# A change to a kernel

A Trainium2 kernel in raw Bass. Each change is traced through the code before it is run; then its result is given, and at the end why.

## The inputs

From the reference program:

~~~python
D_MODEL = 1024
BATCH = 1
SEQ = 256
DEPTH = 2
DEC_BATCH = 8
DEC_SEQ = 4
PAST_LEN = 256
PAGE_SIZE = 128
HEAD_DIM = 64
BLK = 128
ROPE_THETA = 10000.0
LN_EPS = 1e-5
RMS_EPS = 1e-6
TINY = 1e-30
ALPHA = (2 * DEPTH) ** 0.25
BETA = (8 * DEPTH) ** -0.25
N_EVEN = (DEPTH + 1) // 2
N_ODD = DEPTH // 2
HG_HEADS = 8
HG_DK = 64
HG_DV = 64
HG_CHUNK = 64
NSA_HEADS = 8
NSA_KV_HEADS = 2
NSA_GROUP = NSA_HEADS // NSA_KV_HEADS
CMP_BLOCK = 32
SEL_BLOCK = 64
SEL_RATIO = SEL_BLOCK // CMP_BLOCK
SEL_TOPN = 8
SEL_FORCE = 1e4
NSA_WINDOW = 512
EVEN_SPLITS = (HG_HEADS * HG_DK, HG_HEADS * HG_DK, HG_HEADS * HG_DV, HG_HEADS * HG_DV,
               NSA_HEADS * HEAD_DIM, 2 * NSA_KV_HEADS * HEAD_DIM, 2 * NSA_KV_HEADS * HEAD_DIM,
               2 * NSA_KV_HEADS * HEAD_DIM, 3 * NSA_HEADS)
EVEN_IN = sum(EVEN_SPLITS)
EVEN_MIX = HG_HEADS * HG_DV + NSA_HEADS * HEAD_DIM
DIL_HEADS = 16
DIL_CONFIGS = ((128, 1), (512, 4), (2048, 16))
DIL_MAX_WINDOW = 2048
PEER_HEADS = 8
~~~

The reference program's inputs, by name, type and shape:

~~~text
x_prompt: float32 [1, 256, 1024]
x_sample: float32 [8, 4, 1024]
state_hgrn: float32 [1, 8, 8, 64, 64]
cache_cmp_kv: float32 [1, 20, 128, 2, 2, 64]
cache_slc_kv: float32 [1, 20, 128, 2, 2, 64]
cache_win_kv: float32 [1, 8, 256, 2, 2, 64]
cache_dil_kv: float32 [1, 8, 256, 2, 16, 64]
page_table: int32 [8, 2]
hg_gamma: float32 [3, 512]
even_w_in: float32 [1, 1024, 3352]
even_w_out: float32 [1, 1024, 1024]
hg_norm_g: float32 [1, 512]
nsa_cmp_pe: float32 [1, 32, 2, 64]
odd_w_in: float32 [1, 1024, 3072]
odd_w_out: float32 [1, 1024, 1024]
ln_mix_g: float32 [2, 1024]
ln_mix_b: float32 [2, 1024]
peer_w_q: float32 [2, 1024, 2048]
peer_sub_keys: float32 [2, 8, 2, 128, 128]
peer_u: float32 [2, 16384, 1024]
peer_v: float32 [2, 16384, 1024]
ln_ffn_g: float32 [2, 1024]
ln_ffn_b: float32 [2, 1024]
~~~

## The kernel

This version passes the check below. Parts that the changes do not touch are left out, as marked.

~~~python
from contextlib import ExitStack
import numpy as np
import concourse.bass as bass
from concourse import mybir
F32 = mybir.dt.float32
U32 = mybir.dt.uint32
I32 = mybir.dt.int32
ALU = mybir.AluOpType
ACT = mybir.ActivationFunctionType
AX = mybir.AxisListType.X
D = 1024
KC = D // 128
SEQ = 256
DEC_B, DEC_T = 8, 4
NS = DEC_B * DEC_T
# ... lines 16 to 18 left out
NTOK = SEQ + NS
ROWS = (128, 128, NS)
TILES = len(ROWS)
DEPTH = 2
ALPHA = float((2 * DEPTH) ** 0.25)
LN_EPS, RMS_EPS, TINY = 1e-5, 1e-6, 1e-30
HD = 64
SCALE = HD ** -0.5
HG = 8
KV, GR = 2, 4
# ... lines 29 to 32 left out
HP = HEADS // 2
DIL = ((128, 1), (512, 4), (2048, 16))
PH, PK, NK = 8, 16, 128
EXPERTS = NK * NK
SLOTS = PH * PK
RING = 8
GROUP = 2
# ... lines 40 to 42 left out
def shape_constants():
    half = HD // 2
# ... lines 45 to 68 left out
    tok = p % NS
# ... lines 70 to 86 left out
    at, cols = {}, []
# ... lines 88 to 103 left out
class Core:
    def __init__(self, nc, ctx):
        self.nc, self.ctx, self.serial, self.stage_sems = nc, ctx, 0, []
# ... lines 107 to 110 left out
        self.xT = self.sbuf("xT", [128, KC, NTOK])
        self.const = self.sbuf("const", list(CONST.shape))
        self.ps = ctx.enter_context(nc.psum_tensor("ps", [128, 8, 512], F32))
# ... lines 114 to 141 left out
    def sbuf(self, name, shape, dt=F32, ctx=None):
        self.serial += 1
        return (ctx or self.ctx).enter_context(self.nc.sbuf_tensor(f"{name}_{self.serial}", shape, dt))
# ... lines 145 to 151 left out
    def bank(self, b):
        return self.ps[:, b, :]
# ... lines 154 to 159 left out
SMP = slice(0, NS)
def cols(t):
    return slice(COL0[t], COL0[t] + ROWS[t])
# ... lines 163 to 190 left out
def alone(k, *stages, scalar=None, following=()):
    with k.nc.Block() as block:
        @block.tensor
        def _(pe):
            for stage in stages:
                for _ in stage.run("tensor", pe):
                    pass
        @block.vector
        def _(dve):
            for stage in stages:
                for _ in stage.run("vector", dve):
                    pass
        @block.scalar
        def _(act):
            for stage in scalar or stages:
                for _ in stage.run("scalar", act):
                    pass
        @block.gpsimd
        def _(pool):
            for stage in stages:
                if "gpsimd" in stage.parts:
                    stage.parts["gpsimd"](pool)
        @block.sync
        def _(sp):
            for part in ("early loads", "sync"):
                for stage in stages:
                    if part in stage.parts:
                        stage.parts[part](sp)
            for stage in following:
                stage.parts.pop("early loads")(sp)
ALL_BANKS = tuple(range(8))
SIDE_BANKS = tuple(range(2, 8))
def transposes(k, name, groups, banks=ALL_BANKS, loads=(), early=False):
    nc, nb = k.nc, len(banks)
    turned, v_out, s_out, loaded = [k.sem(name, n) for n in ("turned", "v_out", "s_out", "loaded")]
    ident = k.c("ident")
    stage = Stage(k, len(groups) + 1, 1.5)
    sizes = [(srcs[0].shape[0], int(np.prod(srcs[0].shape[1:]))) for srcs, _ in groups]
    outs = ((v_out, nc.vector.tensor_copy), (s_out, nc.scalar.copy))
    def out_view(i):
        (rows, width), (srcs, dst) = sizes[i], groups[i]
        flat = k.bank(banks[i % nb])[0:width, 0:rows * len(srcs)]
        if len(dst.shape) == 3:
            return flat.rearrange("p (a b) -> p a b", b=dst.shape[2])
        return flat
    @stage.on("early loads" if early else "sync")
    def _(sp):
        for dst, src in loads:
            sp.dma_start(dst, src).then_inc(loaded, 16)
    @stage.on("tensor")
    def _(pe):
        if loads:
            pe.wait_ge(loaded, 16 * len(loads))
        for i, (srcs, dst) in enumerate(groups):
            rows, width = sizes[i]
            j = i - nb
            if j >= 0:
                pe.wait_ge((v_out, s_out)[j % 2], j // 2 + 1)
            for n, src in enumerate(srcs):
                last = nc.tensor.transpose(k.bank(banks[i % nb])[0:width, n * rows:(n + 1) * rows], src, ident[0:rows, 0:rows])
            last.then_inc(turned, 1)
            yield
        yield
    def take_out(eng, side):
        done, copy = outs[side]
        yield
        for i in range(len(groups)):
            if i % 2 == side:
                eng.wait_ge(turned, i + 1)
                copy(groups[i][1], out_view(i)).then_inc(done, 1)
            yield
    stage.on("vector")(lambda dve: take_out(dve, 0))
    stage.on("scalar")(lambda act: take_out(act, 1))
    return stage
def transpose_x(k, name, tiles=(0, 1, 2), banks=ALL_BANKS):
    groups = []
    for t in tiles:
        for c in range(0, KC, 4):
            groups.append(([k.x[0:ROWS[t], t, (c + j) * 128:(c + j + 1) * 128] for j in range(4)],
                           k.xT[:, c:c + 4, cols(t)]))
    return transposes(k, name, groups, banks)
def project_rows(k, name, w, widths, out, wbuf, tiles=(0, 1, 2), banks=ALL_BANKS):
    nc, nb, slots = k.nc, len(banks), wbuf.shape[1]
    starts = [sum(widths[:i]) for i in range(len(widths))]
    w_v = w.rearrange("(c p) n -> p c n", p=128)
    landed = [k.sem(name, f"w_landed{i}") for i in range(slots)]
    half_done, product, v_out, s_out = [k.sem(name, n) for n in ("half_done", "product", "v_out", "s_out")]
    n_t = len(tiles)
    loads = [(j, half) for j in range(len(widths)) for half in range(2)]
    jobs = [(j, t) for j in range(len(widths)) for t in tiles]
    ticks = []
    for j in range(len(widths)):
        for half in range(2):
            for t in tiles:
                ticks += [[("multiply", j, half, t, sub)] for sub in range(2)]
# ... lines 286 to 288 left out
    def load(sp, i):
        j, half = loads[i]
        sp.dma_start(wbuf[:, i % slots, :, 0:widths[j]], w_v[:, 4 * half:4 * half + 4, starts[j]:starts[j] + widths[j]])\
          .then_inc(landed[i % slots], 16)
    @stage.on("early loads")
    def _(sp):
        for i in range(slots):
            load(sp, i)
    @stage.on("sync")
    def _(sp):
        for i in range(slots, len(loads)):
            sp.wait_ge(half_done, n_t * (i - slots + 1))
            load(sp, i)
    @stage.on("tensor")
    def _(pe):
        for tick in ticks:
            for what, *rest in tick:
                if what == "multiply":
                    j, half, t, sub = rest
                    i, load = jobs.index((j, t)), 2 * j + half
                    if sub == 0:
                        pe.wait_ge(landed[load % slots], 16 * (load // slots + 1))
                        if half == 0 and i >= nb:
                            pe.wait_ge((v_out, s_out)[(i - nb) % 2], (i - nb) // 2 + 1)
                    for c in (2 * sub, 2 * sub + 1):
                        last = nc.tensor.matmul(k.bank(banks[i % nb])[0:ROWS[t], 0:widths[j]], k.xT[:, 4 * half + c, cols(t)],
                                                wbuf[:, load % slots, c, 0:widths[j]],
                                                start=(half == 0 and c == 0), stop=(half == 1 and c == 3))
# ... lines 317 to 319 left out
    def take_out(eng, side, done, copy):
        for tick in ticks:
            for what, *rest in tick:
                if what == "leave" and rest[0] % 2 == side:
                    i = rest[0]
                    j, t = jobs[i]
                    eng.wait_ge(half_done, 2 * n_t * j + n_t + i % n_t + 1)
                    copy(out(j, t), k.bank(banks[i % nb])[0:ROWS[t], 0:widths[j]]).then_inc(done, 1)
            yield
# ... lines 329 to 338 stand in the diff
    n_cols, n_by = n // 128, len(by)
    stage = Stage(k, 2 * n_cols + 1, 0.7 + n_tok / 256)
    def load(sp, j):
        sp.dma_start(wbuf[:, j % slots, :, :], w_v[:, :, 256 * j:256 * (j + 1)]).then_inc(landed[j % slots], 16)
    @stage.on("early loads")
    def _(sp):
        for j in range(slots):
            load(sp, j)
    @stage.on("sync")
    def _(sp):
        for j in range(slots, n // 256):
            sp.wait_ge(product, 2 * (j - slots + 1))
            load(sp, j)
    @stage.on("tensor")
    def _(pe):
        for i in range(n_cols):
            j = i // 2
            if i % 2 == 0:
# ... lines 357 to 366 stand in the diff
        yield
    def take_out(eng, side, done, copy):
        for _ in range(2):
            yield
# ... lines 371 to 377 stand in the diff
    copies = {"vector": nc.vector.tensor_copy, "scalar": nc.scalar.copy}
    for side, engine in enumerate(by):
        stage.on(engine)(lambda eng, side=side, engine=engine: take_out(eng, side, outs[side], copies[engine]))
    return stage
def norm_first(k, z, stats, variance):
    nc, step = k.nc, k.dve_steps
    for h in range(2):
        step(nc.vector.bn_stats(stats[:, 6 * h:6 * h + 6], z[:, 512 * h:512 * (h + 1)]))
    step(nc.vector.bn_aggr(stats[:, 12:14], stats[:, 0:12]))
# ... lines 387 to 395 left out
def project_out_and_norm(k, name, catT, w_piece, gain, bias, w, gb, z, stats, tiles=(0, 1, 2), banks=ALL_BANKS):
    nc, slots = k.nc, w.shape[1]
    landed = [k.sem(name, f"w_landed{i}") for i in range(slots)]
    row_landed, used, variance, rooted = [k.sem(name, n) for n in ("rows_landed", "w_used", "variance", "rooted")]
    n_t, pieces = len(tiles), KC // 2
# ... lines 401 to 403 left out
    by_tile = slots >= pieces
    order = [(i, n) for n in range(n_t) for i in range(pieces)] if by_tile else [(i, n) for i in range(pieces) for n in range(n_t)]
    def bank(n, h):
        return k.bank(banks[2 * n + h])
    def load(sp, i):
        for dst, src in w_piece(i, w[:, i % slots]):
            sp.dma_start(dst, src).then_inc(landed[i % slots], 16)
    @stage.on("early loads")
    def _(sp):
        for i in range(slots):
            load(sp, i)
    @stage.on("sync")
    def _(sp):
        sp.dma_start(gb[:, 0, :], gain.partition_broadcast(128)).then_inc(row_landed, 16)
        sp.dma_start(gb[:, 1, :], bias.partition_broadcast(128)).then_inc(row_landed, 16)
        for i in range(slots, pieces):
            sp.wait_ge(used, i - slots + 1)
            load(sp, i)
    @stage.on("tensor")
    def _(pe):
        for i, n in order:
            t = tiles[n]
            if n == 0:
                pe.wait_ge(landed[i % slots], 16 * sum(per[j] for j in range(i % slots, i + 1, slots)))
            for h in range(2):
                for c in range(2):
                    last = nc.tensor.matmul(bank(n, h)[0:ROWS[t], :], catT[:, 2 * i + c, cols(t)],
                                            w[:, i % slots, c, 512 * h:512 * (h + 1)],
# ... lines 432 to 435 left out
        for _ in range(3 * n_t):
            yield
    @stage.on("vector")
    def _(dve):
        for _ in range(pieces * n_t * 2):
            yield
        dve.wait_ge(row_landed, 32)
        for n, t in enumerate(tiles):
            dve.wait_ge(used, pieces * (n + 1) if by_tile else pieces)
            r = ROWS[t]
            b = banks[2 * n]
# ... lines 447 to 456 left out
    def _(act):
        for _ in range(pieces * n_t * 2):
            yield
        for n, t in enumerate(tiles):
# ... lines 461 to 465 left out
def rotate(k, src, dst, tile_rows, heads, tmp):
    nc, step = k.nc, k.dve_steps
    t, r = tile_rows
    half = HD // 2
# ... lines 470 to 472 left out
    a, b, c, e = [tmp[0:r, i, 0:heads * half].rearrange("p (h d) -> p h d", d=half) for i in range(4)]
    nc.vector.tensor_tensor(a, s[:, :, 0:half], cos, ALU.mult)
    nc.vector.tensor_tensor(b, s[:, :, half:HD], sin, ALU.mult)
    nc.vector.tensor_tensor(c, s[:, :, 0:half], sin, ALU.mult)
    step(nc.vector.tensor_tensor(e, s[:, :, half:HD], cos, ALU.mult))
    nc.vector.tensor_tensor(d[:, :, 0:half], a, b, ALU.subtract)
    step(nc.vector.tensor_tensor(d[:, :, half:HD], c, e, ALU.add))
def attention(k, name, items, bufs, pairs=(0, 2), turn_banks=(4, 5)):
# ... lines 481 to 486 left out
    rounds = [(i, j) for i, it in enumerate(items) for j in range(len(it["parts"]))]
    rounds_of = {i: [r for r, (ii, _) in enumerate(rounds) if ii == i] for i in range(n_items)}
    leaving = [i for i, it in enumerate(items) if it["leave"]]
# ... lines 490 to 501 left out
    for i in range(n_items):
        ticks.append([("normalise", i)])
        scores(i + 2)
        ticks.append([("turn", rounds_of[i][0]), ("copy", rounds_of[i][0])])
        mask_and_exp(i + 2)
        for r in rounds_of[i]:
            count = len(items[i]["parts"][rounds[r][1]][2])
            for at in range(0, count, 8):
                ticks.append([("values", r, at, min(at + 8, count))])
                if at == 0 and r != rounds_of[i][-1]:
                    ticks[-1] = [("turn", r + 1), ("copy", r + 1)] + ticks[-1]
# ... lines 513 to 529 left out
    def _(pe):
# ... lines 531 to 537 left out
        def turn(r):
# ... lines 539 to 544 left out
            for g in range(it["groups"]):
                last = nc.tensor.transpose(k.bank(turn_banks[r % n_tb])[0:kn, g * 128:g * 128 + it["rows"]],
                                           view(i)[:, g, k0:k0 + kn], k.c("ident")[0:it["rows"], 0:it["rows"]])
            last.then_inc(turned, 1)
        def values(r, a, b):
            i, j = rounds[r]
            k0, kn, mms = items[i]["parts"][j]
            if a == 0:
                pe.wait_ge(copied, r + 1)
                before = sum(1 for n in leaving if n < i)
                if j == 0 and before:
                    pe.wait_ge(left, before)
            for out, lhsT, pick, start, stop in mms[a:b]:
                last = nc.tensor.matmul(out, lhsT, pick(probT[0:kn, r % 2, :]), start=start, stop=stop, skip_group_check=True)
# ... lines 559 to 611 left out
    def _(act):
# ... lines 613 to 619 left out
        def copy(r):
            i, j = rounds[r]
            it = items[i]
            kn, w = it["parts"][j][1], (it["groups"] - 1) * 128 + it["rows"]
            act.wait_ge(turned, r + 1)
            if r >= 2:
                act.wait_ge(summed, r - 1)
            nc.scalar.copy(probT[0:kn, r % 2, 0:w], k.bank(turn_banks[r % n_tb])[0:kn, 0:w]).then_inc(copied, 1)
# ... lines 628 to 635 left out
def attention_buffers(k, name, width, turned, ctx, items=3):
    return (k.sbuf(name + "_prob", [128, items, width], ctx=ctx), k.sbuf(name + "_probT", [128, 2, turned], ctx=ctx),
            k.sbuf(name + "_small", [128, 4, 3, 4], ctx=ctx))
class StateInputs:
# ... lines 640 to 644 left out
    def load(self, k, sp, gamma, state):
# ... lines 646 to 649 left out
def recurrence(k, h, hT, cat, inputs, fin, new, norm_g, state_prompt, state_sample):
# ... lines 651 to 658 left out
    with ExitStack() as ctx:
# ... lines 660 to 670 left out
        with nc.Block() as block:
            @block.tensor
            def _(pe):
                pe.wait_ge(inputs.landed, 16 * inputs.loads)
                nc.tensor.transpose(k.bank(0)[:, 0:12], inputs.gamma[:, :], k.c("ident")[0:12, 0:12]).then_inc(s["gamma_turned"], 1)
# ... lines 676 to 706 left out
        with nc.Block() as block:
            @block.tensor
            def _(pe):
                for n in range(len(LEVELS) + 1):
                    for t in lanes(n):
                        if n:
                            pe.wait_ge(factors[t], n)
                        for hd in range(HG):
                            p = slice(64 * (hd % 2), 64 * (hd % 2) + 64)
                            dst = k.bank(2 * t + hd % 2)[0:ROWS[t], (hd // 2) * ROWS[t]:(hd // 2 + 1) * ROWS[t]]
                            last = nc.tensor.matmul(dst, key[p, hd // 2, cols(t)], pT[p, hd // 2, cols(t)], start=True, stop=True,
                                                    skip_group_check=True)
# ... lines 719 to 766 left out
        with nc.Block() as block:
# ... lines 768 to 783 left out
            def _(pe):
                mm = lambda *a, **b: nc.tensor.matmul(*a, skip_group_check=True, **b)
                for hd in range(HG):
# ... lines 787 to 790 left out
                    place = C4 * odd + c
# ... lines 792 to 902 left out
def sparse_attention(k, h, catT, caches, outs):
    nc, step = k.nc, k.dve_steps
    (cmp_p, cmp_s, slc_p, slc_s, win_p, win_s) = outs
    with ExitStack() as outer:
# ... lines 907 to 910 left out
        qT = {n: k.sbuf("q_T" + n, [128, GR, NTOK], ctx=outer) for n in ("nope", "rope")}
# ... lines 912 to 920 left out
        with nc.Block() as block:
# ... lines 922 to 929 left out
            def _(act):
                for t, r in enumerate(ROWS):
                    src = h[0:r, t, Q0:Q0 + 512].rearrange("p (kv g d) -> p g kv d", kv=KV, g=GR)
                    dst = qn[0:r, t, :].rearrange("p (g kv d) -> p g kv d", kv=KV, g=GR)
                    nc.scalar.copy(dst, src).then_inc(regrouped, 1)
# ... lines 935 to 988 left out
        for t in range(2):
            bank = 6 + t
# ... lines 991 to 1074 left out
def dilated_sample(k, name, q4, cache, qT, kT, val, catT, cached, ctx, banks, pairs, turn_banks, out_bank):
# ... lines 1076 to 1087 left out
    turn_keys = transposes(k, name + "_k", groups, banks, loads[0], True)
# ... lines 1089 to 1095 left out
    def _(dve):
        for c in range(2):
            last = nc.vector.tensor_tensor(q_b[:, c], bc(qT[:, 2 * q4 + c, SMP], 1, DEC_B), k.c("batch_cols"), ALU.mult)
# ... lines 1099 to 1102 left out
    out = lambda g: k.bank(out_bank)[64 * (g % 2):64 * (g % 2) + 64, NS * (g // 2):NS * (g // 2 + 1)]
    for g in range(4):
        p = slice(64 * (g % 2), 64 * (g % 2) + 64)
# ... lines 1106 to 1112 left out
        scores.append((NS * g, NS, PAST, NS, qT[p, hd // 2, SMP], kT[p, hd // 2, SMP], True, True))
# ... lines 1114 to 1116 left out
    item = dict(rows=128, groups=1, n=PAST + NS, mask=k.c("new_mask"), count=k.c("new_count"), gate=None, scores=scores, parts=parts,
                leave=[(catT[:, 2 * q4:2 * q4 + 2, SMP], k.bank(out_bank)[:, 0:2 * NS].rearrange("p (c q) -> p c q", q=NS))])
    return [turn_keys, spread, attention(k, name, [item], bufs, pairs, turn_banks)]
def turn_keys(k, name, sub_keys, keys, keysT, banks):
    return transposes(k, name, [([keys[:, 4 * i + j, :] for j in range(4)], keysT[:, 4 * i:4 * i + 4, :]) for i in range(4)],
                      banks, [(keys[:, :, :], sub_keys.rearrange("h c k d -> k (h c) d"))], True)
def route(k, name, layer, t, qT, keysT, slots, gate, xs, ctx, bank0, routed=None):
    nc, step = k.nc, k.dve_steps
    HC, r, v = 2 * PH, ROWS[t], k.nc.vector
# ... lines 1126 to 1129 left out
    top = k.sbuf(name + "_top", [128, PH, PK], ctx=ctx)
    sel = k.sbuf(name + "_sel", [128, PH, PK], U32, ctx)
    half = k.sbuf(name + "_half", [128, 2, PH, PK], U32, ctx)
    halff = k.sbuf(name + "_halff", [128, 2, PH, PK], ctx=ctx)
    ef = k.sbuf(name + "_ef", [128, 2, PH, PK], ctx=ctx)
    e = k.sbuf(name + "_e", [128, PH, PK], ctx=ctx)
    den = k.sbuf(name + "_den", [128, PH], ctx=ctx)
# ... lines 1137 to 1140 left out
    EXP_TICK = SCORE_TICKS + 2 + 3 * (HC // PIECE) + 2 + 3 * (PH // PIECE) + 10
# ... lines 1142 to 1144 left out
    def _(pe):
        for i in range(HC):
            last = nc.tensor.matmul(k.bank(bank0 + i // 4)[0:r, 128 * (i % 4):128 * (i % 4 + 1)], qT[:, i, cols(t)],
                                    keysT[:, i, :], start=True, stop=True, skip_group_check=True)
# ... lines 1149 to 1152 left out
        for _ in range(TICKS - SCORE_TICKS):
# ... lines 1154 to 1156 left out
        for _ in range(EXP_TICK):
# ... lines 1158 to 1160 left out
        for _ in range(TICKS - EXP_TICK):
            yield
    @stage.on("vector")
    def _(dve):
        count = 0
        for _ in range(SCORE_TICKS):
# ... lines 1167 to 1195 left out
        for _ in sixteen_best(s, val, at, HC):
# ... lines 1197 to 1199 left out
        for hd in range(PH):
# ... lines 1201 to 1206 left out
        for _ in sixteen_best(cand, top, sel, PH):
            count += 1
            yield
        v.tensor_scalar(half[0:r, 0], sel[0:r], 4, None, ALU.logical_shift_right)
        step(v.tensor_scalar(half[0:r, 1], sel[0:r], 15, None, ALU.bitwise_and))
        step(v.tensor_copy(halff[0:r], half[0:r]))
        for c in range(2):
            for op in (ALU.is_equal, ALU.mult):
                for hd in range(PH):
# ... lines 1216 to 1229 left out
        step(v.tensor_scalar(ef[0:r, 0], ef[0:r, 0], float(layer * EXPERTS), None, ALU.add))
        v.tensor_tensor(e[0:r], top[0:r], top[0:r, :, 0:1].broadcast_to([r, PH, PK]), ALU.subtract).then_inc(less, 1)
# ... lines 1232 to 1240 left out
        if t < 2:
            v.tensor_copy(slots, ef[:, 0].rearrange("p h k -> p (h k)"))
            last = v.tensor_copy(gate, e[:].rearrange("p h k -> p (h k)"))
        else:
            for q in range(4):
                some = slice(NS * q, NS * (q + 1))
                v.tensor_copy(slots[some, 0:NS], ef[0:r, 0].rearrange("p h k -> p (h k)")[:, some])
                v.tensor_copy(xs[some, :], k.x[0:NS, 2, :])
                last = v.tensor_copy(gate[some, 0:NS], e[0:r].rearrange("p h k -> p (h k)")[:, some])
        step(last)
        if routed is not None:
            v.memset(k.pad[:, :], 0.0).then_inc(routed, 1)
        while count < TICKS:
# ... lines 1254 to 1273 stand in the diff
        self.k, self.table, self.slots, self.gate, self.xs, self.outs = k, table, slots, gate, xs, outs
        self.gain, self.bias = gain, bias
        self.uv = k.sbuf("uv", [128, RING, 2 * D], ctx=ctx)
        self.dot, self.gelu, self.wgt = [k.sbuf(n, [128, 2, GROUP], ctx=ctx) for n in ("dot", "gelu", "wgt")]
        self.diag = k.sbuf("diag", [128, RING, 128], ctx=ctx)
        self.acc = k.sbuf("acc", [128, D], ctx=ctx)
        self.gb = k.sbuf("ffn_gb", [128, DEPTH, 2, D], ctx=ctx)
        self.z = k.sbuf("ffn_z", [128, D], ctx=ctx)
        self.stats = k.sbuf("ffn_stats", [128, 16], ctx=ctx)
        self.landed = [k.sem(f"row_landed{i}") for i in range(RING)]
        (self.dotted, self.gelued, self.weighed, self.spread, self.used, self.variance, self.rooted, self.rows_in, self.sum_read,
         self.normed, self.routed, self.added, self.folded) = [k.sem(n) for n in (
             "dotted", "gelued", "weighed", "spread", "row_used", "ffn_variance", "ffn_rooted", "ffn_rows_in", "sum_read", "normed",
             "routed", "row_added", "shares_folded")]
        self.n = FIRST[-1]
        self.ticks = self.n + LAG + 3
    def visit(self, s):
        return max(i for i in range(len(VISITS)) if FIRST[i] <= s)
    def at(self, s):
        i = self.visit(s)
        return VISITS[i][1], s - FIRST[i]
# ... lines 1295 to 1297 left out
    def count(self, dve, s):
        return sum(1 for i in range(s + 1) if self.by_dve(i) == dve)
    def shared(self, i):
        return any(self.by_dve(s) for s in range(FIRST[i], FIRST[i + 1]))
    def folds(self, i):
        return sum(1 for n in range(i + 1) if self.shared(n))
    def wait_used(self, eng, s):
        eng.wait_ge(self.added if self.by_dve(s) else self.used, self.count(self.by_dve(s), s))
    def pool(self, pool):
        for s in range(self.n):
# ... lines 1308 to 1313 left out
            self.k.nc.gpsimd.indirect_dma_start(
                out=self.uv[:, s % RING, :], out_offset=None, in_=self.table,
                in_offset=bass.IndirectOffsetOnAxis(ap=self.slots[:, t, j:j + 1], axis=0)).then_inc(self.landed[s % RING], 16)
    def vector(self, dve):
        k, nc = self.k, self.k.nc
        dve.wait_ge(self.rows_in, 16 * 2 * DEPTH)
        def ending(s):
            return next((i for i in range(len(VISITS)) if FIRST[i + 1] - 1 + LAG == s), None)
        for s in range(self.ticks):
            if s < self.n:
# ... lines 1324 to 1329 left out
                ins = nc.vector.tensor_tensor_reduce(self.uv[:, s % RING, 0:D], self.uv[:, s % RING, 0:D], x, 1.0, 0.0, ALU.mult, ALU.add,
# ... lines 1331 to 1342 left out
            if 0 <= q < self.n and self.by_dve(q):
                grp, i, done = q // GROUP, self.visit(q), self.count(True, q) - 1
                w, v = self.wgt[:, grp % 2, q % GROUP:q % GROUP + 1], self.uv[:, q % RING, D:2 * D]
                dve.wait_ge(self.weighed, grp + 1)
                if done:
                    dve.wait_ge(self.added, done)
                if not any(self.by_dve(other) for other in range(FIRST[i], q)):
# ... lines 1350 to 1352 left out
            for later in range(3):
                i = ending(s - later)
                if i is None:
                    continue
                layer, t = VISITS[i]
# ... lines 1358 to 1371 left out
                else:
                    norm_third(k, z, k.x[0:r, t, :], self.gb[0:r, layer, 0, :], self.gb[0:r, layer, 1, :])
                    nc.vector.memset(k.pad[:, :], 0.0).then_inc(self.normed, 1)
            yield
    def scalar(self, act):
        k, nc = self.k, self.k.nc
        for s in range(self.ticks):
# ... lines 1379 to 1384 left out
            if s % GROUP == 0 and 0 < s <= self.n:
                grp = s // GROUP - 1
                act.wait_ge(self.weighed, grp + 1)
                for g in range(GROUP):
                    step = s - GROUP + g
                    if self.by_dve(step):
                        continue
# ... lines 1392 to 1398 left out
            i = next((i for i in range(len(VISITS)) if FIRST[i + 1] - 1 + LAG == s), None)
            if i is not None:
                r = ROWS[VISITS[i][1]]
# ... lines 1402 to 1404 left out
    def tensor(self, pe):
        k, nc = self.k, self.k.nc
        for tick in range(self.ticks):
            s = tick - LAG
            if 0 <= s < self.n:
# ... lines 1410 to 1416 left out
                if not self.by_dve(s):
                    for c in range(2):
                        last = nc.tensor.matmul(k.bank(c)[0:m, :], self.diag[:, s % RING, 0:m],
                                                self.uv[:, s % RING, D + 512 * c:D + 512 * (c + 1)],
                                                start=(j == 0), stop=(j == STEPS[i] - 1 and not self.shared(i)), skip_group_check=True)
                    last.then_inc(self.used, 1)
                if j == STEPS[i] - 1 and self.shared(i):
                    pe.wait_ge(self.added, self.count(True, s))
                    for c in range(2):
                        last = nc.tensor.matmul(k.bank(c)[0:m, :], k.c("ident" if t < 2 else "fold")[:, 0:m],
                                                self.acc[:, 512 * c:512 * (c + 1)], start=False, stop=True, skip_group_check=True)
                    last.then_inc(self.folded, 1)
            yield
    def loads(self, sp):
        for layer in range(DEPTH):
            sp.dma_start(self.gb[:, layer, 0, :], self.gain[layer].partition_broadcast(128)).then_inc(self.rows_in, 16)
# ... lines 1433 to 1441 stand in the diff
def side_ticks(k, stages, name, eng, ended, base):
    for n, stage in enumerate([Stage(k, 0)] + stages):
        yield from stage.run(name, eng)
        eng.drain().then_inc(ended, 1)
        yield
        eng.wait_ge(ended, 4 * (base + n + 1))
        yield
def experts_and_side_work(k, experts, windows):
    ended = k.sem("side_stage_ended")
    spans = []
    for i in range(len(windows)):
        spans.append((windows[i][0], windows[i + 1][0] if i + 1 < len(windows) else experts.ticks))
    def both(name, eng):
        main = {"tensor": experts.tensor, "vector": experts.vector, "scalar": experts.scalar}[name](eng)
        base = 0
        for (a, b), (_, stages) in zip(spans, windows):
# ... lines 1458 to 1461 left out
            done = 0
            for n in range(b - a):
                next(main)
                while done < len(weights) and (n == b - a - 1 or reached[done] * (b - a) <= reached[-1] * (n + 1)):
                    next(side)
                    done += 1
            for _ in side:
                raise AssertionError("side work left over")
        for _ in main:
            raise AssertionError("steps left over")
    with k.nc.Block() as block:
        @block.gpsimd
        def _(pool):
            experts.pool(pool)
# ... lines 1476 to 1485 left out
        def _(sp):
            experts.loads(sp)
            n = 0
            for _, stages in windows:
                if not stages:
                    continue
                chain = [Stage(k, 0)] + stages
                for stage, following in zip(chain, stages + [None]):
                    if "sync" in stage.parts:
                        stage.parts["sync"](sp)
                    if following and "early loads" in following.parts:
                        following.parts["early loads"](sp)
# ... lines 1498 to 1502 left out
            experts.stores(sp)
def dilated_tile(k, name, t, a, o, val, kT):
    r, tiles = ROWS[t], (t,)
    stages = [transpose_x(k, name + "_x", tiles, SIDE_BANKS)]
    with ExitStack() as outer:
        catT = k.xT
        qT = k.sbuf(name + "_qT", [128, HP, COL0[t] + r], ctx=outer)
        cached = k.sbuf(name + "_cache", [128, 2, DEC_B, NPG, 256], ctx=outer) if t == 2 else None
        with ExitStack() as inner:
            qk = k.sbuf(name + "_qk", [128, 1, 2 * D], ctx=inner)
            with ExitStack() as load:
                if t == 2:
                    wbuf = cached[:, :].rearrange("p x b n (c z) -> p (x b n c) z", z=256)\
                        .rearrange("p (s c n) z -> p s c (n z)", s=4, c=4)
                else:
                    wbuf = k.sbuf(name + "_w", [128, 3, 4, 512], ctx=load)
                out = lambda j, _: qk[0:r, 0, 512 * j:512 * (j + 1)] if j < 4 else val[0:r, t, 512 * (j - 4):512 * (j - 3)]
                stages.append(project_rows(k, name + "_in", a["odd_w_in"][0], [512] * 6, out, wbuf, tiles, SIDE_BANKS))
# ... lines 1521 to 1523 left out
            groups = [([qk[0:r, 0, at + 128 * (c + j):at + 128 * (c + j + 1)] for j in range(4)], dst[:, c:c + 4, cols(t)])
                      for dst, at in ((qT, 0), (kT, D)) for c in range(0, HP, 4)]
            stages.append(transposes(k, name + "_qk", groups, SIDE_BANKS))
# ... lines 1527 to 1530 left out
        if t == 2:
            for q4 in range(HEADS // 4):
                with ExitStack() as inner:
                    stages += dilated_sample(k, f"{name}_s{q4}", q4, a["cache_dil_kv"], qT, kT, val, catT, cached, inner, SIDE_BANKS,
                                             (2, 4), (6,), 7)
        else:
            with ExitStack() as inner:
                bufs = attention_buffers(k, f"{name}_p{t}", 512 * (t + 1), 512, inner)
                stages.append(dilated_prompt(k, f"{name}_p{t}", t, qT, kT, val, catT, bufs, (2, 4), (6,), 7))
# ... lines 1540 to 1542 left out
        stages.append(project_out_and_norm(k, name + "_out", catT, lambda i, dst: [(dst, w_v[:, 2 * i:2 * i + 2, :])], a["ln_mix_g"][1],
                                           a["ln_mix_b"][1], w, gb, z, stats, tiles, SIDE_BANKS))
    stages.append(transpose_x(k, name + "_y", tiles, SIDE_BANKS))
    return stages
def late_routing(k, name, t, a, route_tile):
    with ExitStack() as late:
        qT = k.sbuf(name + "_qT", [128, 2 * PH, COL0[t] + ROWS[t]], ctx=late)
        keysT = k.sbuf(name + "_keysT", [128, 2 * PH, NK], ctx=late)
        with ExitStack() as load:
# ... lines 1552 to 1558 stand in the diff
    with ExitStack() as ctx:
        h = k.sbuf("h", [128, TILES, EVEN_ROWS], ctx=ctx)
        w_in = a["even_w_in"][0]
        widths = [512, 512, 512, 512, 280]
        caches = SparseCaches(k, ctx)
        fin = k.sbuf("hg_fin", [128, HG // 2, HD], ctx=ctx)
        new = k.sbuf("hg_new", [128, HG // 2, DEC_B, HD], ctx=ctx)
        with ExitStack() as hg:
            cat = k.sbuf("cat", [128, TILES, 512], ctx=hg)
            hT = k.sbuf("hT", [128, 8, NTOK], ctx=hg)
            state_inputs = StateInputs(k, hg)
            with ExitStack() as load:
                wbuf = k.sbuf("even_w", [128, 4, 4, 512], ctx=load)
                wbuf_T = k.sbuf("even_wT", [128, 3, 8, 256], ctx=load)
                out = lambda j, t: h[0:ROWS[t], t, 512 * j:512 * j + widths[j]]
                rows = project_rows(k, "even", w_in[:, 1024:], widths, out, wbuf)
                columns = project_cols(k, "even_T", w_in, 1024, hT, wbuf_T)
                alone(k, transpose_x(k, "x0"), following=(rows,))
                alone(k, caches.stage(k, state_inputs, a), rows, following=(columns,))
                alone(k, columns)
            recurrence(k, h, hT, cat, state_inputs, fin, new, a["hg_norm_g"][0], o["state_prompt"], o["state_sample"])
            alone(k, transposes(k, "cat", [([cat[0:r, t, 128 * c:128 * (c + 1)] for c in range(4)], k.xT[:, 0:4, cols(t)])
                                           for t, r in enumerate(ROWS)]))
        sparse_attention(k, h, k.xT, caches, [o[n] for n in ("cmp_p", "cmp_s", "slc_p", "slc_s", "win_p", "win_s")])
def build(nc, a, o):
    with ExitStack() as whole:
# ... lines 1585 to 1590 left out
        with ExitStack() as ctx:
            slots = k.sbuf("slots", [128, TILES, SLOTS], U32, ctx)
            gate = k.sbuf("gate", [128, TILES, SLOTS], ctx=ctx)
            xs = k.sbuf("xs", [128, D], ctx=ctx)
            experts = Experts(k, a["experts"], slots, gate, xs, a["ln_ffn_g"], a["ln_ffn_b"], (o["y_prompt"], o["y_sample"]), ctx)
            r = lambda layer, t, qT, keysT, inner, routed=experts.routed: route(
                k, f"route{layer}{t}", layer, t, qT, keysT, slots[:, t], gate[:, t], xs, inner, 0 if routed is None else 2, routed)
            w_out = a["even_w_out"][0]
            def even_piece(i, dst):
                if i < 2:
                    return [(dst, w_out[256 * i:256 * (i + 1)].rearrange("(c p) n -> p c n", p=128))]
                return [(dst[64 * kv:64 * kv + 64], w_out[512 + 256 * kv + 128 * (i - 2):512 + 256 * kv + 128 * (i - 1)]
                         .rearrange("(g d) n -> d g n", d=HD)) for kv in range(KV)]
            with ExitStack() as first:
                qT = k.sbuf("peer_qT", [128, 2 * PH, NTOK], ctx=first)
                keysT = k.sbuf("peer_keysT", [128, 2 * PH, NK], ctx=first)
                wbuf = experts.uv[:, :, :].rearrange("p s (c n) -> p s c n", n=256)
# ... lines 1608 to 1638 stand in the diff
            k.side = False
            experts_and_side_work(k, experts, [(start, work[name]) for name, start, _ in WINDOWS])
_OUTS = [("y_prompt", (1, SEQ, D)), ("y_sample", (DEC_B, DEC_T, D)), ("state_prompt", (1, 1, HG, 64, 64)),
         ("state_sample", (1, DEC_B, HG, 64, 64))]
for _n in ("cmp", "slc", "win"):
    _OUTS += [(_n + "_p", (1, 1, SEQ, 2, KV, HD)), (_n + "_s", (1, DEC_B, DEC_T, 2, KV, HD))]
_OUTS += [("dil_p", (1, 1, SEQ, 2, HEADS, HD)), ("dil_s", (1, DEC_B, DEC_T, 2, HEADS, HD))]
def kernel(**inputs):
    import numpy as _np
# ... lines 1648 to 1653 left out
    given["experts"] = _np.concatenate([u, v], axis=2).reshape(DEPTH * EXPERTS, 2 * D)
# ... lines 1655 to 1661 left out
~~~

## The check

Each version is built for the chip and then run in the instruction-level simulator with its race detector on. The run must end, and the outputs must be finite and agree with the reference within bounds. A version can fail by a data race, a semaphore race, a deadlock, NaN or inf, wrong values, a read of memory that it has not written, or a refusal by the build. The simulator fills memory that was never written with NaN and refuses most reads of bytes that still belong to an earlier tile. The race detector takes semaphore waits and drains, with what follows from them, as order. Queue order serves between TensorE's matmuls and transposes, except in the row-tile case below; on another engine it does not order a compute instruction's write after an earlier compute instruction's read, whatever the distance. It also counts as data races, when nothing orders them, two engines on one PSUM bank and 32-partition quadrant, reads included; two matmuls from different row tiles of one tiling mode into one bank and quadrant; and two Pool instructions in which different Q7 cores both read or both write the same 16 partitions, the cores being counted from each operand's start partition. A wait on an engine's compute instruction covers its earlier compute instructions. Most reads of SBUF or PSUM bytes last written under another tensor's name are refused, padding included.

## Change 1, to the kernel above

~~~diff
--- before.py
+++ after.py
@@ -329,10 +329,12 @@
     stage.on("vector")(lambda dve: take_out(dve, 0, v_out, nc.vector.tensor_copy))
     stage.on("scalar")(lambda act: take_out(act, 1, s_out, nc.scalar.copy))
     return stage
-def project_cols(k, name, w, n, outT, wbuf, tok=slice(0, NTOK), banks=ALL_BANKS, by=("vector", "scalar")):
+def project_cols(k, name, w, n, outT, wbuf, toks=(slice(0, NTOK),), banks=ALL_BANKS, by=("vector", "scalar")):
     nc, nb, slots = k.nc, len(banks), wbuf.shape[1]
     w_v = w.rearrange("(c p) n -> p c n", p=128)
-    n_tok = tok.stop - tok.start
+    sizes = [tok.stop - tok.start for tok in toks]
+    places = [slice(sum(sizes[:i]), sum(sizes[:i + 1])) for i in range(len(toks))]
+    n_tok = sum(sizes)
     landed = [k.sem(name, f"w_landed{i}") for i in range(slots)]
     product = k.sem(name, "product")
     outs = [k.sem(name, {"vector": "v_out", "scalar": "s_out"}[engine]) for engine in by]
@@ -357,10 +359,13 @@
                 pe.wait_ge(landed[j % slots], 16 * (j // slots + 1))
             if i >= nb:
                 pe.wait_ge(outs[(i - nb) % n_by], (i - nb) // n_by + 1)
-            for c in range(KC):
-                last = nc.tensor.matmul(k.bank(banks[i % nb])[:, 0:n_tok], wbuf[:, j % slots, c, 128 * (i % 2):128 * (i % 2 + 1)],
-                                        k.xT[:, c, tok], start=(c == 0), stop=(c == KC - 1))
-                if c == KC // 2 - 1:
+            for half in range(2):
+                for tok, place in zip(toks, places):
+                    for c in range(KC // 2 * half, KC // 2 * (half + 1)):
+                        last = nc.tensor.matmul(k.bank(banks[i % nb])[:, place], wbuf[:, j % slots, c, 128 * (i % 2):128 * (i % 2 + 1)],
+                                                k.xT[:, c, tok], start=(c == 0 and place.start == 0),
+                                                stop=(c == KC - 1 and place.stop == n_tok), skip_group_check=True)
+                if half == 0:
                     yield
             last.then_inc(product, 1)
             yield
@@ -371,7 +376,9 @@
         for i in range(n_cols):
             if i % n_by == side:
                 eng.wait_ge(product, i + 1)
-                copy(outT[:, i, tok], k.bank(banks[i % nb])[:, 0:n_tok]).then_inc(done, 1)
+                for tok, place in zip(toks, places):
+                    last = copy(outT[:, i, tok], k.bank(banks[i % nb])[:, place])
+                last.then_inc(done, 1)
             yield
             if i < n_cols - 1:
                 yield
@@ -1254,20 +1261,20 @@
             count += 1
             yield
     return stage
-ORDER = (2, 0, 1)
-VISITS = [(layer, t) for layer in range(DEPTH) for t in ORDER]
+VISITS = ((0, 0), (0, 2), (0, 1), (1, 0), (1, 1), (1, 2))
 STEPS = [SLOTS // 4 if t == 2 else SLOTS for _, t in VISITS]
 FIRST = [sum(STEPS[:i]) for i in range(len(STEPS) + 1)]
 WINDOWS = (
-    ("route 0 0", FIRST[0], ()),
-    ("route 0 1", FIRST[1], ()),
-    ("mixer 2", FIRST[1] + 30, (3,)),
-    ("route 1 2", FIRST[2] + 16, ()),
-    ("mixer 0", FIRST[2] + 46, (3,)),
-    ("route 1 0", FIRST[3] - 16, ()),
-    ("mixer 1", FIRST[3] + 16, (3,)),
-    ("route 1 1", FIRST[5] - 34, ()),
-    ("nothing", FIRST[5], (3,)),
+    ("route 0 2", FIRST[0], ()),
+    ("route 0 1", FIRST[0] + 60, ()),
+    ("mixer 0", FIRST[1] + 6, (3,)),
+    ("route 1 0", FIRST[3] - 50, ()),
+    ("nothing", FIRST[3] - 10, (3,)),
+    ("mixer 1", FIRST[3] + 6, (3,)),
+    ("route 1 1", FIRST[4] - 44, ()),
+    ("mixer 2", FIRST[4] - 8, (3,)),
+    ("route 1 2", FIRST[5] - 46, ()),
+    ("nothing", FIRST[5] - 10, (3,)),
 )
 class Experts:
     def __init__(self, k, table, slots, gate, xs, gain, bias, outs, ctx):
@@ -1433,9 +1440,10 @@
             sp.dma_start(self.gb[:, layer, 1, :], self.bias[layer].partition_broadcast(128)).then_inc(self.rows_in, 16)
     def stores(self, sp):
         y_prompt, y_sample = self.outs
-        for i in range(len(ORDER)):
-            t = ORDER[i]
-            sp.wait_ge(self.normed, len(ORDER) + i + 1)
+        for i, (layer, t) in enumerate(VISITS):
+            if layer < DEPTH - 1:
+                continue
+            sp.wait_ge(self.normed, i + 1)
             dst = y_prompt[0, 128 * t:128 * (t + 1), :] if t < 2 else y_sample.rearrange("b t d -> (b t) d")
             self.k.store(sp, dst, self.k.x[0:ROWS[t], t, :])
         self.k.wait_for_stores(sp)
@@ -1552,7 +1560,7 @@
             wbuf = k.sbuf(name + "_w", [128, 3, 8, 256], ctx=load)
             keys = k.sbuf(name + "_keys", [128, 2 * PH, 128], ctx=load) if t == 2 else qT[:, :, 0:128]
             stages = [turn_keys(k, name + "_keys", a["peer_sub_keys"][1], keys, keysT, SIDE_BANKS),
-                      project_cols(k, name + "_q", a["peer_w_q"][1], 2 * PH * 128, qT, wbuf, cols(t), SIDE_BANKS)]
+                      project_cols(k, name + "_q", a["peer_w_q"][1], 2 * PH * 128, qT, wbuf, (cols(t),), SIDE_BANKS)]
         with ExitStack() as inner:
             return stages, [route_tile(1, t, qT, keysT, inner)]
 def first_mixer(k, a, o):
@@ -1608,31 +1616,27 @@
                 with ExitStack() as load:
                     keys = k.sbuf("peer_keys", [128, 2 * PH, 128], ctx=load)
                     turn = turn_keys(k, "peer_keys", a["peer_sub_keys"][0], keys, keysT, (6, 7))
-                    qs = k.sbuf("peer_qs", [NS, 2 * PH * 128], ctx=load)
-                    sample_queries = project_rows(k, "peer_qs", a["peer_w_q"][0], [512] * 4, lambda j, _: qs[:, 512 * j:512 * (j + 1)],
-                                                  experts.uv[:, :, :].rearrange("p s (c n) -> p s c n", n=512), (2,), (0, 1, 2, 3, 4, 5))
+                    queries = project_cols(k, "peer_q0", a["peer_w_q"][0], 2 * PH * 128, qT, wbuf, (cols(0),))
                     with ExitStack() as mix:
                         w = k.sbuf("even_w_out", [128, 4, 2, D], ctx=mix)
                         gb, z, stats = experts.gb[:, 0], experts.z, experts.stats
                         alone(k, project_out_and_norm(k, "even_out", k.xT, even_piece, a["ln_mix_g"][0], a["ln_mix_b"][0], w, gb, z, stats),
-                              following=(turn, sample_queries))
+                              following=(turn, queries))
                     alone(k, transpose_x(k, "x1"))
-                    alone(k, turn, sample_queries)
-                    alone(k, transposes(k, "peer_qs_T", [([qs[:, 128 * (4 * i + j):128 * (4 * i + j + 1)] for j in range(4)],
-                                                          qT[:, 4 * i:4 * i + 4, SMP]) for i in range(4)]))
+                    alone(k, turn, queries)
                 with ExitStack() as load:
-                    sample, prompt = r(0, 2, qT, keysT, load, None), project_cols(
-                        k, "peer_qp", a["peer_w_q"][0], 2 * PH * 128, qT, wbuf, slice(NS, NTOK), (4, 5, 6, 7), ("scalar",))
-                    alone(k, sample, prompt, scalar=(prompt, sample))
+                    first_route, rest = r(0, 0, qT, keysT, load, None), project_cols(
+                        k, "peer_q12", a["peer_w_q"][0], 2 * PH * 128, qT, wbuf, (SMP, cols(1)), (4, 5, 6, 7), ("scalar",))
+                    alone(k, first_route, rest, scalar=(rest, first_route))
                 k.side = True
                 work = {"nothing": []}
-                for t in range(2):
+                for t in (2, 1):
                     with ExitStack() as inner:
                         work[f"route 0 {t}"] = [r(0, t, qT, keysT, inner)]
             with ExitStack() as second:
                 val = k.sbuf("dil_val", [128, TILES, D], ctx=second)
                 kT = k.sbuf("dil_kT", [128, HP, NTOK], ctx=second)
-                for t, name in zip(ORDER, ("sample", "first", "last")):
+                for t, name in ((0, "first"), (1, "last"), (2, "sample")):
                     work[f"mixer {t}"] = dilated_tile(k, name, t, a, o, val, kT)
                     late, work[f"route 1 {t}"] = late_routing(k, name, t, a, r)
                     work[f"mixer {t}"] += late
~~~

### Trace

1. The hunks in order.
 - `project_cols`: `tok` becomes a tuple `toks`; new `sizes`, `places`, `n_tok = sum(sizes)`. The default is `(slice(0, NTOK),)`; the default `banks=ALL_BANKS` stays.
 - Its matmul loop: two halves, each over `toks`, into column ranges `place` of one bank; `start` and `stop` depend on `place`.
 - Its `take_out`: one copy per tok, with the increment on the last.
 - `ORDER` goes; `VISITS` becomes (0,0),(0,2),(0,1),(1,0),(1,1),(1,2); `WINDOWS` is rewritten, with "nothing" also in the middle.
 - `stores`: waits on `normed` by visit index.
 - `late_routing`: passes `(cols(t),)`.
 - `build`: `sample_queries`, `peer_qs` and the `peer_qs_T` transposes go. `queries` = `project_cols(..., qT, wbuf, (cols(0),))` runs with `turn`. `first_route` is tile 0, and `rest` covers `(SMP, cols(1))` on banks 4 to 7. Windows and mixers are built in the new order.

2. Two token ranges in one bank. For `rest`, sizes are 32 and 128, so places are 0:32 and 32:160, within 512 columns. Half 0: SMP at c=0 has `start`, then c=1..3; cols(1) at c=0..3 has no start. Is the first cols(1) matmul an add onto stale data? The Trainium skill's PSUM page states that the first matmul's flag clears the bits over the whole 2 KiB bank and the written quadrants. All 128 partitions are written, so columns 32:160 have clear bits and are overwritten, and their bits set. Half 1 (c=4..7) adds to both ranges. `stop` falls once, at c=7 of the second place. The sums are right.

3. Default and single-tok calls. `places` = 0:288 or 0:128, and the order c=0..3, yield, c=4..7, yield matches the earlier tick count. `copy(outT[:, i, tok], ...)` twice with `last.then_inc(done, 1)`: a wait on the last covers the earlier one. This closes.

4. Visits and steps. STEPS = 128, 32, 128, 128, 128, 32; FIRST = 0, 128, 160, 288, 416, 544, 576. Route windows end at 60, 134, 278, 408 and 534, each before its visit's first step at 128, 160, 288, 416 and 544. The routes appear in visit order, so `routed` reaches 1..5 in that order. The pool's own wait is in lines left out (1308 to 1313).

5. Is `xs` overwritten while read? `route 0 2` writes it in ticks 0 to 60, while visit 0 works on tile 0. Visit 1 uses it at 128 to 159. `route 1 2` rewrites it at 498 to 534, after many stages whose `eng.drain().then_inc(ended, 1)` and `eng.wait_ge(ended, ...)` order the DVE. This closes.

6. Mixers. Mixer 0 starts at 134 and needs visit 0's norm, which ends at tick 128+LAG+1; LAG is in lines left out. Mixer 1 follows mixer 0, so tile 1's attention finds `kT` and `val` of tile 0 written. Mixer 2 starts at 408, long after visit 1 ended. The middle "nothing" windows depend on how lines 1458 to 1461 count `base` for empty stages; those are left out. In the sync code an empty window takes `continue`.

7. `stores`: i=3, 4, 5 wait for `normed` 4, 5, 6 and store tiles 0, 1, 2. This agrees with the order in which those visits end.

8. `first_route` with `routed` None takes bank0 = 0, hence banks 0 to 3 (16 matmuls, four a bank); `rest` takes 4 to 7. `first_route` reads `qT[:, i, cols(0)]` = columns 32:160, and `rest` writes 0:32 and 160:288. The sets are disjoint. The scalar order (rest, first_route) makes no cycle visible in the printed lines: `rest` needs only PE and its loads.

9. Buffers of `queries`. `wbuf` is `uv` viewed as [128, 8, 8, 256], eight slots for eight loads; `range(8, 8)` leaves the sync part empty. The loads go out in an earlier `alone` through `following`, while the weights there sit in `even_w_out`. `rest` reloads `uv` in a later block. This closes.

10. Banks in `alone(k, turn, queries)`. `turn` is built with banks `(6, 7)`: four groups, on banks 6, 7, 6, 7. Each group is four 128x128 transposes, so it fills `[0:128, 0:512]`. The removed `sample_queries` had `(0, 1, 2, 3, 4, 5)`. `queries` passes no banks and gets `ALL_BANKS`, so with nb=8 column block i=6 goes to bank 6 and i=7 to bank 7. Is something ordering those matmuls after the copies of `turn`?

11. The PE stream by hand. In `turn`: group 0 to bank 6, group 1 to bank 7; group 2 waits `v_out` >= 1 (group 0 copied), group 3 waits `s_out` >= 1 (group 1 copied). After group 3, PE waits no more. Group 2 is copied by the vector engine after `turned` >= 3, and group 3 by the scalar engine after `turned` >= 4; those copies raise `v_out` and `s_out` to 2, and nobody on PE reads the 2.

12. PE then enters `queries`. For i=0 it waits `landed[0]` >= 16, for i=2 `landed[1]`, for i=4 `landed[2]`, for i=6 `landed[3]`. These come from DMAs issued in the earlier block and say nothing of the copies. The other wait is `if i >= nb: pe.wait_ge(outs[...], ...)`, first taken at i=8. So for i=6 the eight matmuls write `bank(6)[:, 0:128]` with no order after the vector read of `bank(6)[0:128, 0:512]`; for i=7 the same holds for bank 7 against the scalar read.

13. Could an order come from elsewhere? `alone` runs `for stage in stages: for _ in stage.run("tensor", pe)` in one Block, with no drain or barrier between stages; the drains are in `side_ticks`, not used here. PE does not wait on the `queries` copies before i=8 either, which would have covered the vector and scalar queues. The body of `Stage.run` is left out, and no printed line gives it a wait. The 48 matmuls of i=0..5 make time, but elapsed time is no order for the detector. The accesses share bytes, bank and all four quadrants, so a write after an unordered read stands.

14. Weighing. The two-range accumulation, visit order, stores and `xs` close. The unseen lines of step 6 leave only possibilities. The bank 6 and 7 overlap in the first phase is met earliest and exists on every schedule, since no semaphore links those reads to the matmuls. The forecast is a data race between TensorE writes of `queries` and the copies of `turn`.

Verdict before the run: it fails with a data race (chance of passing: 8 in 100).

### Result

The version failed with a data race.

~~~text
PsumBankConflict: PSUM bank conflict (core 0): PE WRITE(ps) and the earlier DVE READ(ps) both use PSUM bank 6, partitions 0-31, and nothing orders them: the earlier instruction is DVE instruction #409 and engine PE is only synchronized with DVE instructions through #408.
Prior Instruction I-2909 : DVE TensorCopy wait:S[peer_keys_turned_162]>=3 out=[dt.float32@peer_keysT_160_set+1024:[[2048, 128], [1, 512]]] in=[dt.float32@ps_set+3072:[[4096, 128], [1, 512]]]  update:S[peer_keys_v_out_163]++1
Current Instruction I-2812 :  PE Matmult wait:S[peer_q0_w_landed3_169]>=16 out=[dt.float32@ps_set+3072:[[4096, 128], [1, 128]]] in=[dt.float32@xT_3_set+32:[[2304, 128], [1, 128]], dt.float32@uv_129_set+6144:[[16384, 128], [1, 128]]] start_tensor_calc=True stop_tensor_calc=False tile_size=(128, 128) tile_position=(0, 0) 
~~~

## Trying a fix

Steps 10 to 13 found it. DVE #409 is the copy behind `peer_keys_turned` >= 3; the PE write, start of block i=6 behind `peer_q0_w_landed3` >= 16, is synchronized only through #408. `queries` needs banks 0 to 5, as the removed `sample_queries` had; bank 7's scalar copy has the same gap.

~~~diff
--- before.py
+++ after.py
@@ -1617,5 +1617,5 @@
                     keys = k.sbuf("peer_keys", [128, 2 * PH, 128], ctx=load)
                     turn = turn_keys(k, "peer_keys", a["peer_sub_keys"][0], keys, keysT, (6, 7))
-                    queries = project_cols(k, "peer_q0", a["peer_w_q"][0], 2 * PH * 128, qT, wbuf, (cols(0),))
+                    queries = project_cols(k, "peer_q0", a["peer_w_q"][0], 2 * PH * 128, qT, wbuf, (cols(0),), (0, 1, 2, 3, 4, 5))
                     with ExitStack() as mix:
                         w = k.sbuf("even_w_out", [128, 4, 2, D], ctx=mix)
~~~

With six banks, `queries` never touches 6 or 7, so the copies of `turn` meet no later TensorE write there. Block i reuses the bank of block i-6 behind its `v_out` or `s_out` wait, and the engine's parity and count match. No semaphore or buffer is added. What remains is what the first fault hid: the middle "nothing" windows and the moments at which mixers start rest on left-out lines. That lowers the chance moderately. Chance of passing: 80 in 100.

The patched version passed the check.

The run confirms that six banks for `queries` end the reported conflict; bank 7 was never reported alone, and the patched version was not run on a chip. The patch cures the fault and gives up two banks of `queries`. A PE wait on the second copies of `turn` would be another place to mend. "meet no later TensorE write there" holds within that Block for the copies of groups 2 and 3: `rest` writes banks 6 and 7 in a later one.

## Why change 1 failed

The deciding rule stands in the stated check and in the Trainium skill's PSUM page: accesses of two engines to one bank and quadrant must be ordered. Before the change, the removed `sample_queries` named banks that `turn` did not use, so no wait was needed.

A chip is exposed: the PSUM page reports that overlapping accesses raise `PSUM_COLLISION` and return wrong data, and a late copy could read query sums. Whether the timing overlaps is not run.

The trace in hindsight. The forecast before the first run was right, and steps 10 to 12 decided it. Step 3 is incomplete: `late_routing` of tile 2 passes `cols(2)`, 32 columns, so `places` is 0:32 there besides 0:288 and 0:128, and a second copy occurs only in `rest`; its conclusion stands. Step 6 and the text of the fix speak of middle "nothing" windows, but `WINDOWS` has only one in the middle; the other stands last.

Step 13's doubt about `Stage.run` is settled: the message shows no order. Steps 4 and 6 also rested partly on left-out lines (the pool's wait, LAG, the `base` count). The patched version keeps the new visits, windows and two-range accumulation, so the check accepts those.

To carry over. When a change gives a stage other PSUM banks, by name or by default, list the banks of the stages sharing its Block. For each bank and quadrant that two of them share, find what orders the new writes after the last copy out of it: a wait, a drain or a chain of them.
